# A change to a kernel

A Trainium2 kernel in Tile. Each change is traced through the code before it is run; then its result is given, and at the end why.

## The inputs

From the reference program:

~~~python
D_MODEL = 1024
BATCH = 1
SEQ = 512
DEPTH = 2
GRID_W = 64
CTX_LEN = 256
N_AB_LAYERS = (DEPTH + 1) // 2
N_SSD_LAYERS = DEPTH // 2
HGRN_HEADS = 4
HGRN_DK = 128
HGRN_DV = 128
HGRN_WIDTH = HGRN_HEADS * HGRN_DK
GLA_CHUNK = 32
NA_HEADS = 8
NA_DH = 64
NA_WIDTH = NA_HEADS * NA_DH
NA_KR = 8
NA_KC = 16
NA_QCB = 16
NA_NCB = GRID_W // NA_QCB
NA_BAND_W = NA_QCB + NA_KC
AB_IN = 5 * HGRN_WIDTH + 3 * NA_WIDTH
AB_MIX = HGRN_HEADS * HGRN_DV + NA_WIDTH
SSD_INNER = 2 * D_MODEL
SSD_HEADDIM = 64
SSD_HEADS = SSD_INNER // SSD_HEADDIM
SSD_GROUPS = 8
SSD_HPG = SSD_HEADS // SSD_GROUPS
SSD_STATE = 128
SSD_CONV = 5
SSD_CHUNK = 64
SSD_CONV_DIM = SSD_INNER + 2 * SSD_GROUPS * SSD_STATE
SSD_IN = SSD_INNER + SSD_CONV_DIM + 2 * SSD_HEADS
N_EXPERTS = 16
EXPERT_FF = 1024
CAPACITY_FACTOR = 2
RMS_EPS = 1e-6
NEG_INF = -1e30
F32 = jnp.float32
kernel_name = 'hybrid_hgrn2_natten_ssd_ecmoe_dit'
_drawn_inputs = setup_inputs
def setup_inputs(seed: int = 0) -> dict:
    key = jax.random.key(seed)
    ks = iter(jax.random.split(key, 32))
    D = D_MODEL
    def nrm(shape, s):
        return jax.random.normal(next(ks), shape, F32) * s
    u_dt = jax.random.uniform(next(ks), (N_SSD_LAYERS, 2, SSD_HEADS), F32)
    dt0 = jnp.exp(u_dt * (math.log(0.1) - math.log(1e-3)) + math.log(1e-3))
    a_init = jax.random.uniform(next(ks), (N_SSD_LAYERS, 2, SSD_HEADS), F32, 1.0, 16.0)
    return {
        'x': nrm((BATCH, SEQ, D), 1.0),
        'c': nrm((BATCH, D), 1.0),
        'ctx': nrm((BATCH, CTX_LEN, D), 1.0),
        'c_ctx': nrm((D,), 1.0),
        'ada_w': nrm((DEPTH, D, 6 * D), 0.5 * D ** -0.5),
        'ada_b': nrm((DEPTH, 6 * D), 0.02),
        'norm_g': 1.0 + nrm((DEPTH, 2, D), 0.02),
        'final_g': 1.0 + nrm((D,), 0.02),
        'ab_w_in': nrm((N_AB_LAYERS, D, AB_IN), D ** -0.5),
        'ab_w_out': nrm((N_AB_LAYERS, AB_MIX, D), AB_MIX ** -0.5),
        'hgrn_lb_logits': nrm((2, N_AB_LAYERS + 1, HGRN_WIDTH), 0.1),
        'hgrn_onorm_g': 1.0 + nrm((N_AB_LAYERS, HGRN_DV), 0.02),
        'na_rpb': nrm((N_AB_LAYERS, NA_HEADS, 2 * NA_KR - 1, 2 * NA_KC - 1), 0.1),
        'ssd_w_in': nrm((N_SSD_LAYERS, D, SSD_IN), D ** -0.5),
        'ssd_conv_w': nrm((N_SSD_LAYERS, SSD_CONV, SSD_CONV_DIM), SSD_CONV ** -0.5),
        'ssd_conv_b': nrm((N_SSD_LAYERS, SSD_CONV_DIM), 0.02),
        'ssd_a_log': jnp.log(a_init),
        'ssd_dt_bias': dt0 + jnp.log(-jnp.expm1(-dt0)),
        'ssd_d': 1.0 + nrm((N_SSD_LAYERS, SSD_HEADS), 0.1),
        'ssd_norm_g': 1.0 + nrm((N_SSD_LAYERS, SSD_INNER), 0.02),
        'ssd_w_out': nrm((N_SSD_LAYERS, SSD_INNER, D), SSD_INNER ** -0.5),
        'moe_router': nrm((DEPTH, D, N_EXPERTS), D ** -0.5),
        'moe_w1': nrm((DEPTH, N_EXPERTS, D, EXPERT_FF), D ** -0.5),
        'moe_w3': nrm((DEPTH, N_EXPERTS, D, EXPERT_FF), D ** -0.5),
        'moe_w2': nrm((DEPTH, N_EXPERTS, EXPERT_FF, D), EXPERT_FF ** -0.5),
    }
def setup_inputs(seed=0):
    import zlib
    import numpy as np
    out = dict(_drawn_inputs(seed))
    spreads = {}
    factors = {'norm_g': 4.77,
     'final_g': 7.937,
     'hgrn_lb_logits': 8.0,
     'hgrn_onorm_g': 8.0,
     'na_rpb': 8.0,
     'ssd_conv_b': 24.44,
     'ssd_d': 38.952,
     'ssd_norm_g': 46.498}
    for name, (base, spread) in spreads.items():
        noise = np.random.default_rng([zlib.crc32(name.encode()), seed]).standard_normal(out[name].shape)
        drawn = base * np.exp(spread * noise) if base else spread * noise
        out[name] = jnp.asarray(drawn.astype(out[name].dtype))
    for name, factor in factors.items():
        out[name] = (out[name] * factor).astype(out[name].dtype)
    return out
~~~

## The kernel

This version passes the check below. Parts that the changes do not touch are left out, as marked.

~~~python
from contextlib import ExitStack
import numpy as np
import concourse.bass as bass
import concourse.tile as tile
from concourse import mybir
from concourse.masks import make_identity
from concourse._compat import with_exitstack
F32 = mybir.dt.float32
F32R = mybir.dt.float32r
I32 = mybir.dt.int32
U32 = mybir.dt.uint32
AF = mybir.ActivationFunctionType
ALU = mybir.AluOpType
AX = mybir.AxisListType
PSUM = bass.MemoryType.PSUM
DRAM = bass.MemoryType.DRAM
D = 1024
KT = 8
LAT = 512
CTX = 256
TOK = LAT + CTX
NTL = LAT // 128
NTC = CTX // 128
NT = NTL + NTC
EPS = 1e-6
WP = 2
NEXP = 16
VEC_ROWS = {}
# ... lines 29 to 34 left out
FC = 640
W1, W2 = ((None, None, None, None, None, None, 2, 0), (0, 0, 0, 4, 4, 4, 4, 4)), 8
NAD, NH, NE, NL = (0, 0, 0, 0, 0, 1, 1, 1), 4, 6, 4
NVEC = -(-(_r + 64) // 128) * 128
@with_exitstack
def kernel_body(ctx: ExitStack, tc: tile.TileContext, A: dict, out: bass.AP):
    nc = tc.nc
    V, S, G, T, SY = nc.vector, nc.scalar, nc.gpsimd, nc.tensor, nc.sync
    const = ctx.enter_context(tc.tile_pool(name="const", bufs=1))
    wpool = ctx.enter_context(tc.tile_pool(name="wpool", bufs=WP))
    ps = ctx.enter_context(tc.tile_pool(name="ps", bufs=1, space=PSUM))
    dram = ctx.enter_context(tc.tile_pool(name="dram", bufs=1, space=DRAM))
    def bank(tag, bufs, shape=None, name=None):
        return ps.tile(shape or [128, 512], F32, tag=tag, bufs=bufs, name=name or tag)
    def o_bank(shape=None):
        return bank("o", 1, shape)
    def mm_bank(shape=None):
        return bank("mm", 3, shape)
    def tp_bank(shape=None):
        return bank("tp", 2, shape)
    def at_bank(shape=None):
        return bank("at", 2, shape)
    def mm(o, l, r, start, stop, **k):
        return T.matmul(o, l, r, start=start, stop=stop, skip_group_check=True, **k)
    ident = const.tile([128, 128], F32, name="ident")
    make_identity(nc, ident)
    def tr(o, i):
        k, b = i.shape[0], i.base_partition()
        if o.base_partition():
            return mm(o, i, ident[b:b + k, b:b + k], True, True)
        else:
            return T.transpose(o, i, ident[b:b + k, b:b + k])
    vecT = const.tile([128, NVEC], F32, name="vecT")
    with tc.tile_pool(name="vload", bufs=1) as vl:
        v = vl.tile([128, NVEC // 128, 128], F32, name="vrow")
# ... lines 70 to 74 left out
    def vec(n, i0=0, cnt=None):
        r, c = VEC_ROWS[n]
        return vecT[:, r + i0: r + (i0 + cnt if cnt is not None else c)]
    sT = const.tile([128, KT, 32], F32, name="sT")
# ... lines 79 to 82 left out
    def clear(p):
        n = p.shape[-1] * (p.shape[-2] if len(p.shape) > 2 else 1)
        o = p if len(p.shape) > 2 else p.rearrange("p (a b) -> p a b", b=128)
        mm(o, zero, zero.unsqueeze(1).to_broadcast([128, n // 128, 128]), True, False)
    def warm(n, after=None):
        p = bank("o", 1, [128, 512], "warm")
        if after is not None:
            if after.dtype == F32:
                mm(p[:64, :after.shape[-1]], vecT[:after.shape[0], NVEC - 64:], after, True, True)
            else:
                r = after.bitcast(mybir.dt.bfloat16)
                mm(p[:64, :r.shape[-1]], zero[:r.shape[0], :64], r, True, True)
        for _ in range(n):
            mm(p.rearrange("p (a b) -> p a b", b=128), zero, zero.unsqueeze(1).to_broadcast([128, 4, 128]), True, True)
    negh = const.tile([128, 8], F32, name="negh")
    G.memset(negh, -0.5)
    sm = ctx.enter_context(tc.tile_pool(name="sm", bufs=2))
    def rsqrt(ms, n, scale, pool=sm, parts=128):
        t = pool.tile([128, n], F32, tag="rs_t", name="rs_t")[:parts]
        y = pool.tile([128, n], F32, tag="rs_y", name="rs_y")[:parts]
        z = pool.tile([128, n], F32, tag="rs_z", name="rs_z")[:parts]
        V.tensor_scalar(t, ms, scale, EPS, op0=ALU.mult, op1=ALU.add)
        G.tensor_tensor(y, t, negh[:parts, :n], ALU.pow)
        V.tensor_tensor(z, y, y, ALU.mult)
        V.tensor_tensor(z, z, t, ALU.mult)
        V.tensor_scalar(z, z, -0.5, 1.5, op0=ALU.mult, op1=ALU.add)
        V.tensor_tensor(y, y, z, ALU.mult)
        return y
    modT = [const.tile([128, 48, 2], F32, name=f"modT{l}") for l in range(2)]
    sel = const.tile([128, 2, 2], F32, name="sel")
    i4 = ident.rearrange("p (t r q) -> p t r q", t=2, r=2)
    V.tensor_tensor(sel, i4[:, :, 0, :2], i4[:, :, 1, :2], ALU.add)
    sel4 = const.tile([128, NEXP], F32, name="sel4")
# ... lines 116 to 118 left out
    def ada_unit(l, u, pool, w=None, bank=tp_bank, eng=None):
        p = bank([128, 128])
        if w is None:
            w = pool.tile([128, KT, 256], F32, tag="w", name="w_ada")
# ... lines 123 to 127 left out
        row = sm.tile([128, 128], F32, name="ada_row", bufs=1)
# ... lines 129 to 139 left out
    def more_ada(n, pool=wpool, bank=tp_bank):
        for _ in range(min(n, len(ada_left))):
            ada_unit(*ada_left.pop(0), pool, bank=bank)
    AB = {}
    def mod_tiles(l, n):
        a = const.tile([128, 8, 2], F32, tag=f"A{n}", name=f"A{l}{n}")
        AB[l, n] = (a, modT[l][:, 3 * n * 8:(3 * n + 1) * 8, :])
        return AB[l, n]
    def mod_part(l, n, k0, k1):
        V.scalar_tensor_tensor(AB[l, n][0][:, k0:k1, :], modT[l][:, (3 * n + 1) * 8 + k0:(3 * n + 1) * 8 + k1, :], 1.0,
                               vec("ng", (l * 2 + n) * 8 + k0, k1 - k0).unsqueeze(2).to_broadcast([128, k1 - k0, 2]),
                               op0=ALU.add, op1=ALU.mult)
    def mod_ab(l, n):
        mod_tiles(l, n)
        mod_part(l, n, 0, 8)
    def row_bcast(dst, col, parts=(0, 128)):
        p0, p1 = parts
        n = dst.shape[-1] // 128
        for h in range(0, n, 4):
            q = tp_bank([128, 4, 128])
            for k in range(h, min(n, h + 4)):
                T.transpose(q[:, k - h, :], col(k).to_broadcast([128, 128]), ident)
            m = min(n, h + 4) - h
            S.copy(dst[p0:p1, h * 128:(h + m) * 128], q[p0:p1, :m, :].rearrange("p a b -> p (a b)"))
    rights = []
    ctx.callback(lambda: [s.close() for s in reversed(rights)])
    def alloc_right(name, bufs):
        st = ExitStack()
        rights.append(st)
        return st.enter_context(tc.tile_pool(name=name, bufs=bufs, side="right"))
    def release_right():
        rights.pop().close()
    class Router:
        def __init__(self, l, nt, pool, xd=None, xnd=None, place=None):
# ... lines 174 to 177 left out
            self.wr = pool.tile([128, KT, NEXP], F32, name="wr")
            S.dma_start(out=self.wr, in_=A["router"][l].rearrange("(k p) e -> p k e", p=128))
            self.tk = [pool.tile([128, 256], F32, name=f"tk{i}") for i in range(2)]
# ... lines 181 to 184 left out
            self.wa = pool.tile([128, n, KT, 32], F32, name="wra")
            G.memset(self.wa, 0.0)
            self.wb = pool.tile([128, n, NEXP], F32, name="wrb")
# ... lines 188 to 191 left out
            row = pool.tile([2, NEXP], F32, name="wrow")
# ... lines 193 to 198 left out
        def features(self, i, x):
            if self.place is not None and i % 2:
                f = self.place.rearrange("p (k c) -> p k c", k=KT)
            elif self.place is not None:
                f = self.pool.tile([128, KT, 128], F32, tag="xs", name="fT")
            else:
                f = self.pool.tile([128, KT, 128], F32, tag="ye", bufs=2, name="fT")
# ... lines 206 to 211 left out
        def norm(self, i, x):
            pool, row = self.pool, slice(i * 128, (i + 1) * 128)
            if self.xd is not None:
                SY.dma_start(out=self.xd[row, :], in_=x)
            junk = pool.tile([128, D], F32, tag="oT", name="rjunk")
            ss = pool.tile([128, 1], F32, name="rss", bufs=2)
            S.activation(junk, x, AF.Square, accum_out=ss)
            r = self.r[i] = pool.tile([128, 1], F32, name="rr", bufs=6)
            V.tensor_copy(r, rsqrt(ss, 1, 1.0 / D))
            xn = pool.tile([128, D], F32, tag="xg", bufs=XB if self.both else 2, name="xn")
            V.tensor_scalar(xn, x, r, None, op0=ALU.mult)
            self.put = SY.dma_start(out=self.xnd[row, :], in_=xn)
        def logits(self, i):
            f, s = self.fT.pop(i), int(i >= NTL)
            p = at_bank([128, 128])
            for k in range(KT):
                o = k % 4 * 32
                mm(p[o:o + 32, :], self.wa[:, s, k, :], f[:, k, :], k < 4, k >= 4)
            t = self.lg[i] = self.pool.tile([128, 128], F32, tag=("xs", "oh")[self.l], name="lgT", bufs=2)
            S.copy(t, p)
        def scores(self, i):
# ... lines 233 to 235 left out
            lg = self.pool.tile([128, NEXP], F32, name="lg", bufs=2)
            nm = self.pool.tile([128, 2], F32, name="rnm", bufs=2)
# ... lines 238 to 247 left out
        def top(self):
            rp = self.pool
            gate = const.tile([128, NEXP], F32, tag="gateS", name=f"gateS{self.l}")
            R = 80 if self.both else 48
            top = rp.tile([128, 64], F32, name="top")
            ix = rp.tile([128, 64], U32, name="ix")
            ixf = rp.tile([128, 64], F32, name="ixf")
# ... lines 255 to 263 left out
            rv = rp.tile([128, 2, 64], F32, name="rv")
# ... lines 265 to 276 left out
            m = rp.tile([128, 2, 2, NEXP], F32, name="tkm")
            f = rp.tile([128, NEXP], F32, name="tkf")
# ... lines 279 to 284 left out
            if self.both:
                idx = const.tile([128, NEXP], I32, name="idxS")
# ... lines 287 to 294 left out
            idx = const.tile([128, 2, NEXP // 2], F32, tag="idxS", name="idxP")
# ... lines 296 to 301 left out
    class Loader:
        def __init__(self, l):
            def up(e):
                return [A[w][l, e, c * 256:(c + 1) * 256, :] for c in range(4) for w in ("w1", "w3")]
            def down(e):
                return [A["w2"][l, e, c * 256:(c + 1) * 256, :] for c in range(4)]
            self.left = up(0)
            for e in range(1, NEXP):
                self.left += down(e - 1) + up(e) if l and e == NEXP - 1 else up(e) + down(e - 1)
            self.left += down(NEXP - 1)
            self.slots, self.once, self.n, self.ready = [], [], 0, []
        def add(self, pool, n):
            self.slots += [pool] * n
        def fetch(self, n=1, eng=SY):
            for _ in range(n):
                if self.once:
                    w = self.once.pop(0)
                else:
                    w = self.slots[self.n % len(self.slots)].tile([128, 2, D], F32, tag="w", name="w_moe")
                    self.n += 1
                eng.dma_start(out=w, in_=self.left.pop(0).rearrange("(k p) f -> p k f", p=128))
                self.ready.append(w)
        def load_ada(self, n):
            r = []
            for l, u in [ada_left.pop(0) for _ in range(n)]:
                w = self.spare([128, KT, 256], F32)
                SY.dma_start(out=w, in_=A["ada_w"][l, :, u * 256:(u + 1) * 256].rearrange("(k p) f -> p k f", p=128))
                r.append((l, u, None, w))
            return r
        def spare(self, shape, dtype):
            self.n += 1
            return self.slots[(self.n - 1) % len(self.slots)].tile(shape, dtype, tag="w", name="spare")
        def get(self):
            if not self.ready:
                self.fetch()
            return self.ready.pop(0)
    def land(x, i, kept, s):
        for j in range(2):
            p = mm_bank()
            cs = slice(j * 512, (j + 1) * 512)
            for n, (oh, t) in enumerate(kept):
                land_mm[0] = mm(p, oh[s, i * 128:(i + 1) * 128], t[s, cs], n == 0, n == len(kept) - 1)
            V.tensor_tensor(x[i][:, cs], x[i][:, cs], p, ALU.add)
        return x[i]
    def moe_both(gate, idx, xd, xnd, ld, mp, mq):
        a, b = AB[0, 1]
        m5 = mp.tile([128, D], F32, tag="gate", bufs=2, name="m5")
# ... lines 349 to 351 left out
        def rows_of(e):
            xg = mp.tile([128, D], F32, tag="xg", bufs=XB, name="xg")
            g = G.indirect_dma_start(out=xg[:96, :], out_offset=None, in_=xnd[:, :],
                                     in_offset=bass.IndirectOffsetOnAxis(ap=idx[:96, e:e + 1], axis=0))
            gathered.append(g)
            return xg
        def up(e, xg):
            xs = mp.tile([128, KT, 96], F32, tag="xs", bufs=2, name="xs")
# ... lines 360 to 369 left out
            B = [mm_bank() for _ in range(3)]
# ... lines 371 to 376 left out
                    def u(bk, pos, w, t, j):
                        up_mm[0] = mm(B[bk][pos * 32:(pos + 1) * 32, :], xs[:, k, t * 32:(t + 1) * 32],
                           w[:, kk, j * 512:(j + 1) * 512], *f)
# ... lines 380 to 389 left out
            ha = mp.tile([128, 512], F32, tag="h", bufs=4, name="ha")
            hb = mp.tile([128, 512], F32, tag="h", bufs=4, name="hb")
# ... lines 392 to 396 left out
        def turn(hab):
            ha, hb = hab
            hh = mq.tile([128, KT, 96], F32R, bufs=2, name="hT_h")
            hl = mq.tile([128, KT, 96], F32R, bufs=2, name="hT_l")
# ... lines 401 to 412 left out
        def down(e, hT):
            hh, hl = hT
            y = [at_bank() for _ in range(2)]
            for c in range(4):
                w2 = ld.get()
                for kk in range(2):
                    k = c * 2 + kk
                    if e < NEXP - 1:
                        wh, wl = (mp.tile([128, D], F32R, tag="big", bufs=6, name="w2_s") for _ in range(2))
# ... lines 422 to 431 left out
            ye = mp.tile([128, D], F32, tag="ye", bufs=2, name="ye")
# ... lines 433 to 439 left out
        def scatter(e, ye):
            G.indirect_dma_start(out=xd[:, :], out_offset=bass.IndirectOffsetOnAxis(ap=idx[:96, e:e + 1], axis=0),
                                 in_=ye[:96, :], in_offset=None, compute_op=ALU.add)
        def keep(e, ye):
            f = mp.tile([128, 1], F32, name="oh_i")
            t = mp.tile([128, TOK], F32, tag="gate", bufs=2, name="oh_t")
            o = mp.tile([128, TOK], F32R, tag="xs", bufs=2, name="oh")
            G.iota(t, pattern=[[1, TOK]], base=0, channel_multiplier=0, allow_small_or_imprecise_dtypes=True)
            V.tensor_copy(f[:96], idx[:96, e:e + 1])
            V.tensor_scalar(o[:96], t[:96], f[:96], None, op0=ALU.is_equal)
            h, lo = (mp.tile([128, D], F32R, tag="xg", bufs=XB, name="ye_s") for _ in range(2))
            S.copy(h[:96], ye[:96])
            V.tensor_tensor(lo[:96], ye[:96], h[:96].bitcast(F32), ALU.subtract)
            kept[:] = [(o, h), (o, lo)]
# ... lines 454 to 472 left out
        for i in range(NT):
            x.append(mp.tile([128, D], F32, tag="big", bufs=6, name="x_moe"))
# ... lines 475 to 477 left out
        def ada(n, mm_):
            with tc.issue_after(mm_.ins):
                for _ in range(min(n, len(late))):
                    ada_unit(*late.pop(0), eng=S)
# ... lines 482 to 487 left out
    def moe_lat(gate, idx, row, x, r, xnd, ld, mp, gt, after):
        a, b = AB[1, 1]
        ohs, kept, y2 = [], [], [None]
        def rows_of(n):
            xg = mp.tile([128, D], F32, tag="xg", bufs=2, name="xg")
            G.indirect_dma_start(out=xg, out_offset=None, in_=xnd[:, :],
                                 in_offset=bass.IndirectOffsetOnAxis(ap=row[:, n:n + 1], axis=0))
            return xg
        def pick(n):
            oh = mp.tile([128, LAT], F32R, name="oh", bufs=2)
# ... lines 498 to 510 left out
            xs[0] = mp.tile([128, KT, 128], F32, name="xs")
# ... lines 512 to 529 left out
        def up(e):
            s = slice(e % 2 * 64, e % 2 * 64 + 64)
            B = [mm_bank() for _ in range(2)]
# ... lines 533 to 541 left out
            ha = mp.tile([128, 512], F32, tag="h", bufs=HB, name="ha")
# ... lines 543 to 545 left out
        def turn(ha):
            q = tp_bank([128, 4, 128])
            for k in range(4):
                tr(q[:, k, :], ha[:, k * 128:(k + 1) * 128])
            S.copy(hT, q)
            return hT.rearrange("p a (b c) -> p a b c", b=2)
        def down(e, hT):
# ... lines 553 to 562 left out
            if e % 2 == 0:
                y2[0] = mp.tile([128, 2, D], F32R, tag="pair", name="y_s")
# ... lines 565 to 575 left out
        iota = mp.tile([128, LAT], F32, name="iota")
        G.iota(iota, pattern=[[1, LAT]], base=0, channel_multiplier=0, allow_small_or_imprecise_dtypes=True)
        o2 = mp.tile([128, 2, NTL, 128], F32, tag="oT", name="o2")
# ... lines 579 to 584 left out
        for e in range(NEXP):
# ... lines 586 to 594 left out
            if e == 1:
                gx[0] = gt.tile([128, 2, D], F32, tag="gate", name="m5")
# ... lines 597 to 604 left out
    def split(raw, n):
        w = []
        for q in range(2):
            r = raw[:, q * 4:(q + 1) * 4, :]
            t = wsp_cur[0].tile([128, 2, 4, n], F32R, tag="w", name="w_s")
            wh, wl = t[:, 0], t[:, 1]
            S.copy(wh, r)
            V.tensor_tensor(wl, r, wh.bitcast(F32), ALU.subtract)
            w.append((wh, wl))
        return w
    def load_split(src, n=256):
        raw = wpool.tile([128, 8, n], F32, tag="w", name="w_raw")
        SY.dma_start(out=raw, in_=src.rearrange("(k p) f -> p k f", p=128))
        return split(raw, n)
    def cols(src, c0s):
        def fill(raw):
            n = 256 // len(c0s)
            for i, c0 in enumerate(c0s):
                SY.dma_start(out=raw[:, :, i * n:(i + 1) * n],
                             in_=src[:, c0:c0 + n].rearrange("(k p) f -> p k f", p=128))
        return fill
    def wide(t):
        return t.rearrange("p (k a) f -> p k (a f)", a=2)
    def rows(src, k0, c0):
        def fill(raw):
            SY.dma_start(out=wide(raw), in_=src[k0 * 128:(k0 + 4) * 128, c0:c0 + 512]
                         .rearrange("(k p) f -> p k f", p=128))
        return fill
    class Stream:
        def __init__(self, chunks):
            self.left, self.raw, self.ready = list(chunks), [], []
            self.load()
            self.load()
        def load(self):
            if self.left and len(self.raw) < WP:
                raw = wpool.tile([128, 8, 256], F32, tag="w", name="w_raw")
                self.left.pop(0)(raw)
                self.raw.append(raw)
        def ahead(self):
# ... lines 644 to 647 left out
            t = wsp_cur[0].tile([128, 2, 4, 256], F32R, tag="w", name="w_s")
# ... lines 649 to 655 left out
        def get(self):
            while len(self.ready) < 2:
                self.ahead()
            w, self.ready = self.ready, []
            return w
        def get_rows(self):
            return [tuple(wide(t)[:, k] for t in hl) for hl in self.get() for k in range(2)]
    def split_evac(dh, dl, p, a, b, eng, pool):
        S.activation(dh, p, AF.Identity, bias=b, scale=a)
        t = pool.tile([128, 512], F32, tag="h", bufs=4, name="sp_t")[:, :p.shape[-1]]
        V.tensor_scalar(t, p, a, b, op0=ALU.mult, op1=ALU.add)
        eng.tensor_tensor(dl, t, dh.bitcast(F32), ALU.subtract)
    def normalise(tiles, pool):
        ss = pool.tile([128, 8], F32, name="ss")
        junk = pool.tile([128, D], F32, tag="xg", bufs=XB, name="junk")
        nt = len(tiles)
        for i, x in enumerate(tiles):
            S.activation(junk, x, AF.Square, accum_out=ss[:, i:i + 1])
        for i0, i1 in ((0, NTL), (NTL, nt)):
            if i1 > i0:
                r = rsqrt(ss[:, i0:i1], i1 - i0, 1.0 / D)
                for i in range(i0, i1):
                    V.tensor_scalar(tiles[i], tiles[i], r[:, i - i0:i - i0 + 1], None, op0=ALU.mult)
# ... lines 679 to 692 left out
    fm_last = [None]
    def gemm_fm(w, c0, lat=True, ctxp=True, m=128):
        xh, xl = xh_cur[0], xl_cur[0]
        pl = mm_bank([128, 512]) if lat else None
# ... lines 697 to 706 left out
    def gemm_tm(w, i, p):
        xh, xl = xh_cur[0], xl_cur[0]
        s = slice(i * 128, (i + 1) * 128)
        for k in range(KT):
            h, lo = (t[:, k % 4, :] for t in w[k // 4])
            mm(p, xh[:, k, s], h, k == 0, False)
            mm(p, xh[:, k, s], lo, False, False)
            mm(p, xl[:, k, s], h, False, k == KT - 1)
    with ExitStack() as mb, ExitStack() as mx:
        wsp = mb.enter_context(tc.tile_pool(name="wsp", bufs=4))
        xst = mx.enter_context(ExitStack())
        xT = xst.enter_context(tc.tile_pool(name="xT", bufs=1))
        xh = xT.tile([128, KT, TOK], F32R, tag="xh", name="xh")
        xl = xT.tile([128, KT, TOK], F32R, tag="xl", name="xl")
        wsp_cur[0], xh_cur[0], xl_cur[0] = wsp, xh, xl
        with tc.tile_pool(name="x0p", bufs=1, side="right") as x0p:
            xnT = x0p.tile([128, KT, TOK], F32, name="xnT")
            with tc.tile_pool(name="a0p", bufs=4, side="right") as a0p:
                tiles = []
                for i in range(NT):
                    x = x0p.tile([128, D], F32, name=f"x0_{i}")
# ... lines 728 to 737 left out
                for k in range(KT):
# ... lines 739 to 742 left out
                    t = x0p.tile([128, TOK], F32, name="sp_t", bufs=3)
# ... lines 744 to 749 left out
        mixd = dram.tile([KT, 128, TOK], F32, name="mixd")
        gst = mx.enter_context(ExitStack())
        gi = gst.enter_context(tc.tile_pool(name="gla_in", bufs=1, side="right"))
# ... lines 753 to 757 left out
        with tc.tile_pool(name="na", bufs=1, side="right") as na:
            nvc = na.tile([128, NTC, 512], F32, name="nvc")
            nvd = dram.tile([LAT, 512], F32, name="nvd")
# ... lines 761 to 773 left out
            for i, p in enumerate(p6):
                if i < NTL:
                    t = na.tile([128, 512], F32, tag="pe", name="nvs", bufs=3)
# ... lines 777 to 782 left out
            def softmax_tail(pS, nm, n):
                pe = na.tile([128, 512], F32, name="pe", bufs=3)
                se = na.tile([128, 2], F32, name="se", bufs=3)
                w = 512 // n
                for i in range(n):
                    S.activation(pe[:, i * w:(i + 1) * w], pS[:, i * w:(i + 1) * w], AF.Exp,
                                 bias=nm[:, i:i + 1], scale=1.0, accum_out=se[:, i:i + 1])
                V.reciprocal(se[:, :n], se[:, :n])
                for i in range(n):
                    V.tensor_scalar(pe[:, i * w:(i + 1) * w], pe[:, i * w:(i + 1) * w], se[:, i:i + 1], None,
                                    op0=ALU.mult)
                return pe
            for pr in range(4):
                bias = []
                for e in range(2):
                    t = na.tile([128, 3, 256], F32, name="bias", bufs=3)
# ... lines 799 to 803 left out
                vb = na.tile([128, 4, 2, 128], F32, name="vb", bufs=2)
# ... lines 805 to 810 left out
                kk = [gi.tile([128, 2, TOK], F32R, tag="v", bufs=2, name="kk") if pr % 2 == 0 else
                      na.tile([128, 2, TOK], F32R, name=f"kk{e}") for e in range(2)]
# ... lines 813 to 822 left out
                q2 = [gi.tile([128, TOK], F32R, tag="z", bufs=6, name="q_s") for _ in range(2)]
                qt_ = na.tile([128, TOK], F32, name="qt")
# ... lines 825 to 832 left out
                om = na.tile([128, TOK], F32, name="om")
                pO = bank("o", 1, [128, 4, 128])
                clear(pO)
                for j in range(4):
# ... lines 837 to 839 left out
                    for e in range(2):
# ... lines 841 to 849 left out
                        nm = na.tile([128, 2], F32, name="nm", bufs=3)
# ... lines 851 to 855 left out
                        pts_e = na.tile([128, 4, 128], F32, name="ptT", bufs=3)
# ... lines 857 to 869 left out
                for e in range(2):
# ... lines 871 to 875 left out
                    nm = na.tile([128, 2], F32, name="nm", bufs=3)
# ... lines 877 to 882 left out
                    pts_e = na.tile([128, 2, 256], F32, name="ptT", bufs=3)
# ... lines 884 to 891 left out
        with tc.tile_pool(name="gla", bufs=1, side="right") as gl:
            NCH = TOK // 32
            mask = gl.tile([128, TOK], mybir.dt.bfloat16, name="cmask")
            G.memset(mask, 1.0)
            G.memset(mask.rearrange("p (c t) -> p c t", t=32)[:, :, 0:1], 0.0)
            tri = [gl.tile([128, 128], F32, name=f"tri{d}") for d in range(2)]
# ... lines 898 to 903 left out
            mx_ = gl.tile([128, 2, 4], F32, name="lb_m")
            ex = gl.tile([128, 2, 2, 4], F32, name="lb_e")
            lb = gl.tile([128, 2, 4], F32, name="lb")
            om = gl.tile([128, 2, 4], F32, name="om")
            nom = gl.tile([128, 2, 4], F32, name="nom")
# ... lines 909 to 917 left out
            def tm_chunk(tag, bufs, silu):
                o = gi.tile([128, NT, 256], F32, tag=tag, bufs=bufs, name=tag)
# ... lines 920 to 930 left out
            def fm_pair(fn, tag, bufs):
                w = ws.get()
                r = []
                for e in range(2):
                    pl, pc = gemm_fm(w, e * 128)
                    o = gi.tile([128, TOK], F32, tag=tag, bufs=bufs, name=tag)
                    S.activation(o[:, :LAT], pl, fn)
                    S.activation(o[:, LAT:], pc, fn)
                    r.append(o)
                    ws.ahead()
                return r
            def ch(t):
                return t.rearrange("p (c t) -> p c t", t=32)
            def bc(s, n=32):
                return s.to_broadcast(list(s.shape[:-1]) + [n])
            def prep(hp, e, d):
# ... lines 947 to 949 left out
                cum = gl.tile([128, TOK], F32, name="cum", bufs=2)
# ... lines 951 to 956 left out
                q = gl.tile([128, 4, TOK], F32, name="Q", bufs=2)
                q4 = gl.tile([128, 6, 32], F32, name="Q4", bufs=2)
                kin = gl.tile([128, TOK], F32, name="kin", bufs=2)
# ... lines 960 to 965 left out
                ecl = gl.tile([128, NCH, 1], F32, name="ecl", bufs=2)
                enl = gl.tile([128, NCH, 1], F32, name="enl", bufs=2)
                wsb = gl.tile([128, 6, 4, 1], F32, name="wsb", bufs=2)
# ... lines 969 to 994 left out
            def chain(hp, e, d, po, ops):
# ... lines 996 to 999 left out
                ksT = gl.tile([128, NT, 128], F32, name="ksT", bufs=2)
# ... lines 1001 to 1005 left out
                at = gl.tile([128, NT, 128], F32, name="AT", bufs=1)
# ... lines 1007 to 1022 left out
                sx = gl.tile([128, 5, 128], F32, name="SX", bufs=2)
# ... lines 1024 to 1044 left out
            def finish(hp, e, po):
                h, g = 2 * hp + e, st[hp]["g"]
                r_ = []
                for t0, t1 in ((0, NTL), (NTL, NT)):
                    n = t1 - t0
                    p_ = po[t0 > 0][:, :n, :]
                    oe = gl.tile([128, n, 128], F32, name=f"oe{n}")
                    ms = gl.tile([128, 4], F32, name="oms", bufs=2)
# ... lines 1053 to 1059 left out
            def store(hp, e, oes):
                h = 2 * hp + e
                ostg = gl.tile([128, TOK], F32, name="ostg")
# ... lines 1063 to 1082 left out
            def gemms(hp, what):
                if what == "z":
                    z = st[hp].setdefault("z", [])
                    z.append(fm_pair(AF.Sigmoid, "z", 6))
                elif what == "q":
                    st[hp]["q"] = fm_pair(AF.Silu, "qs", 2)
                elif what == "v":
                    st[hp]["v"] = tm_chunk("v", 2, False)
                else:
                    st[hp]["g"] = tm_chunk("g", 1, True)
# ... lines 1093 to 1100 left out
            for n, (hp, e, d) in enumerate(seq_):
# ... lines 1102 to 1118 left out
                if n == 5:
                    xst.close()
                    mixp = mb.enter_context(tc.tile_pool(name="mix", bufs=6))
                    for i in order:
                        mix[i] = mixp.tile([128, 2, KT, 128], F32R, tag="w", name="mix")
                        t = gi.tile([128, 6, 128], F32, tag="z", bufs=6, name="mixin")
# ... lines 1125 to 1149 left out
        xd = dram.tile([TOK, D], F32, name="xd")
        xnd = dram.tile([TOK, D], F32, name="xnd")
# ... lines 1152 to 1154 left out
        for i in order:
            x[i] = op.tile([128, D], F32, tag="big", bufs=6, name=f"x_res{i}")
# ... lines 1157 to 1164 left out
        for s in range(2):
            gr = op.tile([128, D], F32, tag="gate", bufs=2, name=f"gate{s}")
            row_bcast(gr, lambda k: modT[0][:, 16 + k, s:s + 1])
            gate.append(gr)
        def residual(i, p, cs, eng):
            t = op.tile([128, 512], F32, tag="h", bufs=4, name="ytmp")
            V.tensor_tensor(t, p, gate[i >= NTL][:, cs], ALU.mult)
            eng.tensor_tensor(x[i][:, cs], x[i][:, cs], t, ALU.add)
# ... lines 1173 to 1195 left out
        oq = mb.enter_context(tc.tile_pool(name="outq", bufs=1))
# ... lines 1197 to 1206 left out
    with ExitStack() as mb:
        wsp = wsp_cur[0] = mb.enter_context(tc.tile_pool(name="wsp1", bufs=3))
        gt = mb.enter_context(tc.tile_pool(name="gate1", bufs=1))
        mx = mb.enter_context(ExitStack())
        xT = mx.enter_context(tc.tile_pool(name="xT1", bufs=1))
        xh = xT.tile([128, KT, TOK], F32R, tag="xh", name="xh1")
        xl = xT.tile([128, KT, TOK], F32R, tag="xl", name="xl1")
# ... lines 1214 to 1220 left out
        yd = dram.tile([16, 128, LAT], F32, name="yd")
        acd = dram.tile([64, LAT], F32, name="acd")
        lad = dram.tile([64, 4], F32, name="lad")
        with ExitStack() as sx:
            sp = sx.enter_context(tc.tile_pool(name="ssc", bufs=1, side="right"))
            tri = [sp.tile([128, 128], F32, name=f"stri{d}") for d in range(2)]
            for d in range(2):
                sgn = 1 - 2 * d
                G.memset(tri[d], 1.0)
                G.affine_select(out=tri[d], in_=tri[d], pattern=[[sgn, 128]], compare_op=ALU.is_ge, fill=0.0,
                                base=0, channel_multiplier=-sgn)
            ones = sp.tile([128, 1], F32, name="ones")
            G.memset(ones, 1.0)
            cwh = sp.tile([128, 160], F32, name="cwh")
            cbh = sp.tile([128, 32], F32, name="cbh")
            V.tensor_scalar(cwh, vec("cw"), 0.5, None, op0=ALU.mult)
            V.tensor_scalar(cbh, vec("cb"), 0.5, None, op0=ALU.mult)
            acT = sp.tile([128, NTL, 64], F32, name="acT")
            adT = sp.tile([128, NTL, 64], F32, name="adT")
            weT = sp.tile([128, NT, 64], F32, name="weT")
            eb = sp.tile([128, 64, 4], F32, name="eb")
            sp = sx.enter_context(tc.tile_pool(name="ssd", bufs=1, side="right"))
# ... lines 1243 to 1245 left out
            dt = sp.tile([64, TOK], F32, tag="xw", name="dt")
            e_ = sp.tile([64, TOK], F32, tag="mt", bufs=2, name="dte")
            l_ = sp.tile([64, TOK], F32, tag="mt", bufs=2, name="dtl")
            ac = sp.tile([64, TOK], F32, tag="st", name="ac")
            msk = sp.tile([64, TOK], F32, tag="zs", name="dmask")
            na_ = sp.tile([64, 1], F32, name="nega")
# ... lines 1252 to 1266 left out
            ad = sp.tile([64, LAT], F32, tag="y", bufs=2, name="ad")
# ... lines 1268 to 1270 left out
            for d in range(2):
                q = slice(d * 32, (d + 1) * 32)
                for t0, t1 in ((0, LAT), (LAT, TOK)):
                    o, i = ac[q, t0:t1], e_[q, t0:t1]
                    if d:
                        o, i = o[:, ::-1], i[:, ::-1]
                    V.tensor_tensor_scan(o, msk[q, t0:t1], i, 0.0, ALU.mult, ALU.add)
            V.tensor_tensor(ad, ac[:, :LAT], ad, ALU.subtract)
            lat_ = sp.tile([64, 4], F32, name="la")
            for d in range(2):
                q = slice(d * 32, (d + 1) * 32)
                for t0, t1, n in ((0, LAT, 4), (LAT, TOK, 1)):
                    v3 = ac[q, t0:t1].rearrange("p (c t) -> p c t", c=n)
                    w = v3.shape[2]
                    la = v3[:, :, w - 1:w] if d == 0 else v3[:, :, 0:1]
# ... lines 1286 to 1290 left out
            S.activation(l_, l_, AF.Exp)
            V.tensor_tensor(l_, l_, dt, ALU.mult)
            S.dma_start(out=acd[:, :], in_=ac[:, :LAT])
            S.dma_start(out=eb.rearrange("p a b -> p (a b)"),
                        in_=lad.rearrange("a b -> (a b)").partition_broadcast(128))
            S.activation(eb, eb, AF.Exp)
            for t, o, n in ((ac, acT, NTL), (ad, adT, NTL), (l_, weT, NT)):
                q = tp_bank([128, 8, 64])
# ... lines 1299 to 1301 left out
            us = [sp.tile([128, 776], F32, name=f"u{i}") for i in range(2)]
            for u in us:
                G.memset(u, 0.0)
            def conv(pl, pc, cblk, dst, nu):
# ... lines 1306 to 1310 left out
                acc = sp.tile([128, 770], F32, name="acc", bufs=2)
# ... lines 1312 to 1319 left out
            def norm_group(g, ys, sqs):
                spare_bank = at_bank if g < 7 else lambda shape: bank("o", 1, shape)
                pm = spare_bank([128, 4])
                for c in range(4):
                    for m in range(2):
                        mm(pm[:, c:c + 1], sqs[m][:, c * 128:(c + 1) * 128], ones, m == 0, m == 1)
                r = rsqrt(pm, 4, 1.0 / 256)
                pr_ = spare_bank([128, 4, 128])
                for c in range(4):
                    T.transpose(pr_[:, c, :], r[:, c:c + 1].to_broadcast([128, 128]), ident)
                for m in range(2):
                    blk = g * 2 + m
                    V.scalar_tensor_tensor(ys[m], ys[m], vec("sng", blk, 1), pr_.rearrange("p a b -> p (a b)"),
                                           op0=ALU.mult, op1=ALU.mult)
                    SY.dma_start(out=yd[blk], in_=ys[m])
            nu, tail = 0, None
            for g in range(8):
                xg = sp.tile([128, 2, TOK], F32, name="xg", bufs=2)
                bT = sp.tile([128, TOK], F32, name="bT")
                cT = sp.tile([128, LAT], F32, name="cT", bufs=2)
                zs = sp.tile([128, 2, LAT], F32, tag="zs", name="zs")
                xk = sp.tile([128, NT, 256], F32, name="xk", bufs=2)
                bk = sp.tile([128, NT, 128], F32, name="bk")
# ... lines 1343 to 1351 left out
                raw = wpool.tile([128, 8, 256], F32, tag="w", name="w_raw")
# ... lines 1353 to 1375 left out
                for c in range(4):
                    cs = slice(c * 128, (c + 1) * 128)
                    mm(p[:, c, :], bT[:, cs], cT[:, cs], True, True)
                cb = []
                for d in range(2):
                    t = sp.tile([128, 4, 128], F32, name=f"cb{d}")
                    V.tensor_tensor(t, p, tri[d].unsqueeze(1).to_broadcast([128, 4, 128]), ALU.mult)
                    cb.append(t)
                xw = sp.tile([128, NT, 2, 256], F32, name="xw")
                we = weT.rearrange("p t (d g h) -> p t d g h", d=2, g=8)[:, :, :, g, :]
                ebg = eb.rearrange("p (d g h) c -> p d g h c", d=2, g=8)[:, :, g, :, :]
                for i in (4, 5, 0, 3, 1, 2):
# ... lines 1388 to 1392 left out
                st = sp.tile([128, 4, 2, 256], F32, name="st")
# ... lines 1394 to 1420 left out
                if g == 7:
                    mx.close()
                    yp = mb.enter_context(tc.tile_pool(name="yA", bufs=3))
                    ld = Loader(1)
                    ld.add(mb.enter_context(tc.tile_pool(name="yC", bufs=3)), 3)
# ... lines 1426 to 1428 left out
                for m in range(2):
                    py = bank("o", 1, [128, 4, 128])
                    clear(py)
                    hm = slice(m * 128, (m + 1) * 128)
                    for d in range(2):
                        col = d * 32 + g * 4 + m * 2
                        R = sp.tile([128, 2, 4, 128], F32, name="R", bufs=2)
                        S.dma_start(out=R.rearrange("p h a b -> p (h a b)"),
                                    in_=acd[col:col + 2, :].rearrange("h t -> (h t)").partition_broadcast(128))
                        mt = sp.tile([128, 2, 4, 128], F32, name="mt", bufs=2)
                        for hh in range(2):
                            for c in range(4):
                                h = col + hh
                                V.tensor_scalar(mt[:, hh, c, :], R[:, hh, c, :], acT[:, c, h:h + 1], adT[:, c, h:h + 1],
                                                op0=ALU.min, op1=ALU.subtract)
                        S.activation(mt, mt, AF.Exp)
                        V.tensor_tensor(mt, mt, cb[d].unsqueeze(1).to_broadcast([128, 2, 4, 128]), ALU.mult)
                        S.activation(R, R, AF.Exp)
                        G.tensor_tensor(R, R, cT.rearrange("p (a b) -> p a b", a=4).unsqueeze(1).to_broadcast([128, 2, 4, 128]),
                                        ALU.mult)
                        def heads(c, w, r, last):
                            for hh in range(2):
                                mm(py[hh * 64:(hh + 1) * 64, c, :], w[:, hm][:, hh * 64:(hh + 1) * 64], r[:, hh, c, :], False, last)
                        for c in range(4):
                            heads(c, xk[:, c], mt, False)
                        for n in range(4):
                            heads(n if d == 0 else 3 - n, st[:, n, d], R, True)
                    y = sp.tile([128, LAT], F32, name="y", bufs=2)
                    sq = sp.tile([128, LAT], F32, name="ysq", bufs=2)
                    blk = g * 2 + m
                    V.scalar_tensor_tensor(y, xg[:, m, :LAT], vec("dsk", blk, 1), py.rearrange("p a b -> p (a b)"),
                                           op0=ALU.mult, op1=ALU.add)
                    V.scalar_tensor_tensor(y, y, 0.5, zs[:, m, :], op0=ALU.mult, op1=ALU.mult)
                    S.activation(sq, y, AF.Square)
                    sqs.append(sq)
                    ys.append(y)
                tail = lambda g=g, ys=ys, sqs=sqs: norm_group(g, ys, sqs)
                more_ada(min(2, len(ada_left) - NL))
            tail()
            y2 = {}
            def load_y(j, pool, tag, bufs, weights=0):
                y = y2[j] = yp.tile([128, 2, 2, LAT], F32R, tag="w", name="y_s")
                for m in range(2):
                    t = pool.tile([128, 770] if tag == "acc" else [128, LAT], F32, tag=tag, name="yin", bufs=bufs)[:, :LAT]
                    g = SY.dma_start(out=t, in_=yd[2 * j + m])
                    S.copy(y[:, m, 0], t)
                    V.tensor_tensor(y[:, m, 1], t, y[:, m, 0].bitcast(F32), ALU.subtract)
                with tc.issue_after(g.ins):
                    ld.fetch(weights)
                return g
            ws = Stream([rows(A["ssd_w_out"], k0, c0) for c0, ks in ((0, (0, 4, 8)), (512, (8,)), (0, (12,)), (512, (12, 0, 4))) for k0 in ks])
            def project(banks, k0, first, last, done=None):
                wo = ws.get_rows()
                def add(i, kk):
                    y, m, (h, lo), s = y2[(k0 + kk) // 2], kk % 2, wo[kk], slice(i * 128, (i + 1) * 128)
                    mm(banks[i], y[:, m, 0, s], h, first and kk == 0, False)
                    mm(banks[i], y[:, m, 0, s], lo, False, False)
                    mm(banks[i], y[:, m, 1, s], h, False, last and kk == 3)
# ... lines 1487 to 1496 left out
            gx = gt.tile([128, 2, D], F32, tag="gate", name="gate1")
# ... lines 1498 to 1519 left out
        ld.once = [op.tile([128, 2, D], F32, tag="pair", name="w_once")]
        load_y(0, *st_, 1)
        x = [op.tile([128, D], F32, tag="big", bufs=4, name=f"x_res1{i}") for i in range(NTL)]
        for i in range(NTL):
            g = SY.dma_start(out=x[i], in_=xd[i * 128:(i + 1) * 128, :])
        def residual(i, p, cs, eng):
            t = op.tile([128, 512], F32, tag="h", bufs=HB, name="ytmp")
            V.tensor_tensor(t, p, gr[:, cs], ALU.mult)
            eng.tensor_tensor(x[i][:, cs], x[i][:, cs], t, ALU.add)
        for i, p in enumerate(banks):
            residual(i, p, slice(0, 512), G)
        xnd = dram.tile([LAT, D], F32, name="xnd1")
        rt = Router(1, NTL, op, xnd=xnd, place=ft)
        def done(i):
            residual(i, banks2[i], slice(512, 1024), V)
            rt.features(i, x[i])
            rt.norm(i, x[i])
            if i >= 1:
                rt.logits(i - 1)
            if i >= 2:
                rt.scores(i - 2)
# ... lines 1541 to 1546 left out
        ld.add(mb.enter_context(tc.tile_pool(name="wB1b", bufs=1)), 1)
# ... lines 1548 to 1551 left out
        with tc.issue_after(g.ins):
            ld.fetch(len(ld.slots) - ld.n + len(ld.once))
            ld.once = [gt.tile([128, 2, D], F32, tag="gate", name="w_once")]
# ... lines 1555 to 1563 left out
        def load_fg(ld):
            ld.fetch(len(ld.left))
            t = ld.spare([128, 2, D], F32)
            fin.extend((t[:, 0, :], t[:, 1, :]))
            G.dma_start(out=fin[0], in_=A["final_g"].partition_broadcast(128))
        landed = moe_lat(g1, i1, r1, x, rt.r, xnd, ld, op, gt, load_fg)
    fg, junk = fin
    for i in range(NTL):
        x = landed(i)
        ss = sm.tile([128, 1], F32, name="fss")
        S.activation(junk, x, AF.Square, accum_out=ss)
# ... lines 1575 to 1583 left out
    def put(n, v):
        r, c = VEC_ROWS[n]
        v = np.ascontiguousarray(v).reshape(c, -1)
        rows[r:r + c, :v.shape[1]] = v
# ... lines 1588 to 1621 left out
def kernel(**inputs):
# ... lines 1623 to 1626 left out
    for name, a in layout(inputs).items():
        a = np.ascontiguousarray(a)
        arrays[f"in_{name}_dram"] = a
        aps[name] = nc.dram_tensor(f"in_{name}_dram", a.shape, mybir.dt.from_np(a.dtype), kind="ExternalInput").ap()
    out = nc.dram_tensor("out_0_dram", (1, LAT, D), F32, kind="ExternalOutput").ap()
# ... lines 1632 to 1636 left out
~~~

## The check

Each version is built for the chip and then run in the instruction-level simulator with its race detector on. The run must end, and the outputs must be finite and agree with the reference within bounds. A version can fail by a data race, a semaphore race, a deadlock, NaN or inf, wrong values, a read of memory that it has not written, or a refusal by the build. The simulator fills memory that was never written with NaN and refuses most reads of bytes that still belong to an earlier tile. Tile gives a tile its slot at its first write; tiles of one tag take their slots in the order in which the code first writes them, while other ready work may be reordered; a deadlock over slots is found when the kernel is built.

## Change 1, to the kernel above

~~~diff
--- before.py
+++ after.py
@@ -1235,8 +1235,7 @@
             cbh = sp.tile([128, 32], F32, name="cbh")
             V.tensor_scalar(cwh, vec("cw"), 0.5, None, op0=ALU.mult)
             V.tensor_scalar(cbh, vec("cb"), 0.5, None, op0=ALU.mult)
-            acT = sp.tile([128, NTL, 64], F32, name="acT")
-            adT = sp.tile([128, NTL, 64], F32, name="adT")
+            adN = sp.tile([128, NTL, 64], F32, name="adN")
             weT = sp.tile([128, NT, 64], F32, name="weT")
             eb = sp.tile([128, 64, 4], F32, name="eb")
             sp = sx.enter_context(tc.tile_pool(name="ssd", bufs=1, side="right"))
@@ -1275,7 +1274,7 @@
                     if d:
                         o, i = o[:, ::-1], i[:, ::-1]
                     V.tensor_tensor_scan(o, msk[q, t0:t1], i, 0.0, ALU.mult, ALU.add)
-            V.tensor_tensor(ad, ac[:, :LAT], ad, ALU.subtract)
+            V.tensor_tensor(ad, ad, ac[:, :LAT], ALU.subtract)
             lat_ = sp.tile([64, 4], F32, name="la")
             for d in range(2):
                 q = slice(d * 32, (d + 1) * 32)
@@ -1294,7 +1293,7 @@
             S.dma_start(out=eb.rearrange("p a b -> p (a b)"),
                         in_=lad.rearrange("a b -> (a b)").partition_broadcast(128))
             S.activation(eb, eb, AF.Exp)
-            for t, o, n in ((ac, acT, NTL), (ad, adT, NTL), (l_, weT, NT)):
+            for t, o, n in ((ad, adN, NTL), (l_, weT, NT)):
                 q = tp_bank([128, 8, 64])
                 for i in range(n):
                     tr(q[:, i, :], t[:, i * 128:(i + 1) * 128])
@@ -1321,8 +1320,7 @@
                 spare_bank = at_bank if g < 7 else lambda shape: bank("o", 1, shape)
                 pm = spare_bank([128, 4])
                 for c in range(4):
-                    for m in range(2):
-                        mm(pm[:, c:c + 1], sqs[m][:, c * 128:(c + 1) * 128], ones, m == 0, m == 1)
+                    mm(pm[:, c:c + 1], sqs[0][:, c * 128:(c + 1) * 128], ones, True, True)
                 r = rsqrt(pm, 4, 1.0 / 256)
                 pr_ = spare_bank([128, 4, 128])
                 for c in range(4):
@@ -1332,6 +1330,12 @@
                     V.scalar_tensor_tensor(ys[m], ys[m], vec("sng", blk, 1), pr_.rearrange("p a b -> p (a b)"),
                                            op0=ALU.mult, op1=ALU.mult)
                     SY.dma_start(out=yd[blk], in_=ys[m])
+            def decay(mt, R, col):
+                for hh in range(2):
+                    for c in range(4):
+                        S.activation(mt[:, hh, c, :], R[:, hh, c, :], AF.Exp, bias=adN[:, c, col + hh:col + hh + 1])
+            def masked(mt, cb):
+                V.scalar_tensor_tensor(mt, mt, 1e30, cb.unsqueeze(1).to_broadcast([128, 2, 4, 128]), op0=ALU.min, op1=ALU.mult)
             nu, tail = 0, None
             for g in range(8):
                 xg = sp.tile([128, 2, TOK], F32, name="xg", bufs=2)
@@ -1430,29 +1434,30 @@
                     py = bank("o", 1, [128, 4, 128])
                     clear(py)
                     hm = slice(m * 128, (m + 1) * 128)
+                    def heads(c, w, r, last):
+                        for hh in range(2):
+                            mm(py[hh * 64:(hh + 1) * 64, c, :], w[:, hm][:, hh * 64:(hh + 1) * 64], r[:, hh, c, :], False, last)
+                    mts, Rs = [], []
                     for d in range(2):
                         col = d * 32 + g * 4 + m * 2
                         R = sp.tile([128, 2, 4, 128], F32, name="R", bufs=2)
                         S.dma_start(out=R.rearrange("p h a b -> p (h a b)"),
                                     in_=acd[col:col + 2, :].rearrange("h t -> (h t)").partition_broadcast(128))
                         mt = sp.tile([128, 2, 4, 128], F32, name="mt", bufs=2)
-                        for hh in range(2):
-                            for c in range(4):
-                                h = col + hh
-                                V.tensor_scalar(mt[:, hh, c, :], R[:, hh, c, :], acT[:, c, h:h + 1], adT[:, c, h:h + 1],
-                                                op0=ALU.min, op1=ALU.subtract)
-                        S.activation(mt, mt, AF.Exp)
-                        V.tensor_tensor(mt, mt, cb[d].unsqueeze(1).to_broadcast([128, 2, 4, 128]), ALU.mult)
+                        decay(mt, R, col)
+                        masked(mt, cb[d])
                         S.activation(R, R, AF.Exp)
                         G.tensor_tensor(R, R, cT.rearrange("p (a b) -> p a b", a=4).unsqueeze(1).to_broadcast([128, 2, 4, 128]),
                                         ALU.mult)
-                        def heads(c, w, r, last):
-                            for hh in range(2):
-                                mm(py[hh * 64:(hh + 1) * 64, c, :], w[:, hm][:, hh * 64:(hh + 1) * 64], r[:, hh, c, :], False, last)
-                        for c in range(4):
-                            heads(c, xk[:, c], mt, False)
-                        for n in range(4):
-                            heads(n if d == 0 else 3 - n, st[:, n, d], R, True)
+                        mts.append(mt)
+                        Rs.append(R)
+                    V.tensor_tensor(mts[0], mts[0], mts[1], ALU.add)
+                    for n in range(4):
+                        heads(n, st[:, n, 0], Rs[0], False)
+                    for c in range(4):
+                        heads(c, xk[:, c], mts[0], False)
+                    for n in range(4):
+                        heads(3 - n, st[:, n, 1], Rs[1], True)
                     y = sp.tile([128, LAT], F32, name="y", bufs=2)
                     sq = sp.tile([128, LAT], F32, name="ysq", bufs=2)
                     blk = g * 2 + m
@@ -1462,6 +1467,7 @@
                     S.activation(sq, y, AF.Square)
                     sqs.append(sq)
                     ys.append(y)
+                G.tensor_tensor(sqs[0], sqs[0], sqs[1], ALU.add)
                 tail = lambda g=g, ys=ys, sqs=sqs: norm_group(g, ys, sqs)
                 more_ada(min(2, len(ada_left) - NL))
             tail()
~~~

### Trace

1. Hunks, in order.
 - `acT` and `adT` become one `adN` [128, 4, 64]: pool "ssc" shrinks by 1 KiB per partition.
 - The `ad` subtraction swaps its operands.
 - The transposes into [token, column] form run for `ad` and `l_` only.
 - `norm_group` makes one matmul per column of `pm`, from `sqs[0]`.
 - New helpers `decay` (ScalarE, 8 activations) and `masked` (VectorE).
 - The m loop keeps both directions' `mt` and `R`, sums the `mt` tiles, and issues 12 `heads` calls instead of 16 into `py`, tag "o", one bank.
 - `G.tensor_tensor` adds `sqs[1]` into `sqs[0]`.

2. The sign. Before, `ad` = ac − ad0 and the exponent was min(R, ac_s) − ac_s + ad0. Now `V.tensor_tensor(ad, ad, ac[:, :LAT], ALU.subtract)` gives ad0 − ac, and `bias=adN[...]` adds it, so the exponent is R − ac_s + ad0. Where R ≤ ac_s the two agree. The lines that fill ad0 (1268-1270) are left out, but its role follows from the old formula. The in-place output has the same shape and partitions as its input, so each element is read at its own position.

3. Who writes `adN` before `decay` reads it? The loop `for t, o, n in ((ad, adN, NTL), (l_, weT, NT))` keeps the same `tr` into `q`; the copy to `o` is in 1299-1301, left out, and was generic in `o`. No printed line still names `acT` or `adT`. The column index is `col + hh`; for d=1, g=7, m=1 it is 32+28+2+1 = 63, inside 64. Each bias is [128, 1] fp32 in SBUF, and the Trainium skill's ScalarE page says ACTIVATE computes func(scale*in + bias) with such a per-partition operand. The operand form is legal.

4. The lost clamp. Does the exponent overflow where t and s are in the wrong order? For d=0, ac falls with time within a 128-token chunk, so R_t − ac_s is positive for t < s. `ssd_a_log` gives decay rates from 1 to 16, and `norm_g` is scaled by 4.77, so the dt projection has a spread of several units. Sums over up to 127 steps can exceed 88 comfortably. Exp can therefore yield +inf in `mt`.

5. Does that inf reach a sum? `masked` does min with 1e30 first, then multiplies by `cb`: inf becomes 1e30. `cb[d]` is p times `tri[d]`, and `affine_select(... fill=0.0)` puts exact zeros at precisely the wrongly ordered pairs; d=0 keeps t ≥ s, d=1 keeps t ≤ s. So 1e30 · 0 = 0, never inf · 0. On retained pairs R ≤ ac_s, the exponent is at most ad0, and the cap does not touch them. The value after the mask equals the old one. What remains is an intermediate inf in SBUF between `decay` and `masked`. The stated condition requires outputs to be finite; whether an instruction that produces inf is itself refused is not shown by the code.

6. Is `masked` legal? Its order (out, in0, scalar, in1) matches the existing `V.scalar_tensor_tensor(y, y, 0.5, zs...)`. Both tensor inputs are SBUF, start at partition 0 and have shape [128, 2, 4, 128]. They start in the same quadrant, so the skill's two-input hang condition does not arise.

7. Slots. `R` and `mt` have `bufs=2`. For m=0, d=0 and d=1 take both slots. At m=1 the first `R` needs slot 0, freed by `heads(n, st[:, n, 0], Rs[0], False)`; `mts[0]` is freed by the `xk` matmuls and `mts[1]` by the VectorE add. None of these reads needs an m=1 tile, so no cycle forms. The early `e_` and `l_` share tag "mt", with their last reads before the g loop as before.

8. The accumulation. Old: sum over d of xk·mt_d plus state terms. New: xk·(mt_0 + mt_1) plus the same state terms; `xk[:, c]` carries no d, so this factors. `clear(py)` starts every column of the bank with zeros, and all 12 calls pass start False. Each quadrant and column then adds. `R` for d=1 still uses `3 - n` with `st[:, n, 1]`, the index pair transposed from `heads(3 - n, st[:, n, d])`.

9. That last pairing needs checking: old calls were `heads(n if d == 0 else 3 - n, st[:, n, d], R, True)`, so for d=1, c=3−n and w=`st[:, n, 1]`. New: `heads(3 - n, st[:, n, 1], Rs[1], True)`. They are identical. `heads` is defined inside the m loop after `py` and `hm`, and called only there.

10. The squares. `sqs` holds two "ysq" tiles. The GpSimd add runs after both Square activations, ordered by Tile's tracking, with SBUF operands only. `tail` is traced after it, so `pm` reads the sum; start and stop are both True per column, and nothing accumulates afterwards. At g=0 and g=7 the same order holds. The next group's first `sq` waits for the `pm` matmuls, whose inputs were already available. Summing before the ones-matmul changes only rounding.

11. The decay read and in-place exp of `R`: `decay` reads `R` on ScalarE, then `S.activation(R, R, AF.Exp)` overwrites it later in the same FIFO, with tracked dependencies. GpSimd multiplies after that. There is no unordered pair.

12. Weighing: algebra, slots, PSUM groups and operand forms all close. The riskiest new access is the unclamped Exp, whose inf is closed by `op0=ALU.min` with 1e30 before the zero mask. The forecast is a pass, with residual risk that a non-finite intermediate is itself rejected.

Verdict before the run: it passes the check (chance of passing: 66 in 100).

### Result

The version produced NaN or inf.

~~~text
NonfiniteError: dt.float32@R_11539_set:[[1024, 128], [1, 128]]_acted has 782 nonfinite elements, 4.77294921875%
~~~

## Trying a fix

Step 4 derives the overflow and step 12 names the risk that struck. The 128-by-128 `R` pattern is one Exp in `decay`: 782 of 16384 results, 4.77%, are nonfinite. The cap in `masked` comes too late; a repair must bound the exponent before Exp.

~~~diff
--- before.py
+++ after.py
@@ -1334,7 +1334,9 @@
                 for hh in range(2):
                     for c in range(4):
-                        S.activation(mt[:, hh, c, :], R[:, hh, c, :], AF.Exp, bias=adN[:, c, col + hh:col + hh + 1])
+                        S.activation(mt[:, hh, c, :], R[:, hh, c, :], AF.Identity, bias=adN[:, c, col + hh:col + hh + 1], scale=1.0)
+                V.tensor_scalar(mt, mt, 60.0, None, op0=ALU.min)
+                S.activation(mt, mt, AF.Exp)
             def masked(mt, cb):
-                V.scalar_tensor_tensor(mt, mt, 1e30, cb.unsqueeze(1).to_broadcast([128, 2, 4, 128]), op0=ALU.min, op1=ALU.mult)
+                V.tensor_tensor(mt, mt, cb.unsqueeze(1).to_broadcast([128, 2, 4, 128]), ALU.mult)
             nu, tail = 0, None
             for g in range(8):
~~~

Identity forms the same biased exponent, and the cap at 60 keeps Exp near 1.1e26 at most, finite before the exact zeros of `cb` remove it. Retained exponents stay at or below ad0, likely a logarithm of `dt` far under 60. No tile or byte is added; the in-place steps are ordered by Tile. The merged `py` sums and the GpSimd add of squares may not have been reached by the failing run, so a hidden fault remains possible. Chance of passing: 85 in 100.

The patched version passed the check.

The pass confirms that an exponent bounded before Exp clears the finding, and it exercises the merged `py` sums and the added squares too; the patched version was not run on a chip. It cures the overflow. Given up is Exp with the bias in one step: Identity, a `min` on VectorE and a second pass on ScalarE replace it. That retained exponents stay far under 60 was a guess at left-out lines.

## Why change 1 failed

The deciding rule is the check's "NaN or inf", here applied to an activation result rather than to an output. Before the change, `op0=ALU.min` against `acT` bounded the exponent by ad0 on every entry, the discarded ones included. On a chip the failing version's arithmetic would likely survive: the cap and the exact zeros of `cb` remove the bad entries, whether Exp gives inf or a large finite value (not run).

The trace in hindsight. Step 5 went wrong. Step 4 had found that "Exp can therefore yield +inf in `mt`". Step 5 then closed it on the final products, "1e30 · 0 = 0, never inf · 0", and read the condition as outputs being finite, though it left open whether an instruction that produces inf is itself refused. The check lists "NaN or inf" as a failure of its own beside wrong values, so an intermediate inf could fail the version even where the products after the mask are right.

Step 12 repeats the error by letting `op0=ALU.min` close the access, though it keeps a rejected intermediate as residual risk. Step 8 also calls the d=1 index pair "transposed" from the old call, which is false; step 9 corrects it, since the two calls are identical. The sign and the `adN` bias operand in steps 2 and 3, the slots in step 7 and the factoring in step 8 hold and carry into the patched version.

To carry over. When a change moves a clamp or mask from before an Exp to after it, evaluate the Exp's argument on the entries the mask discards; under a check that rejects inf on the way, a later `min` or a zero factor does not save it.
